# A change to a kernel

A Trainium2 kernel in raw Bass. Each change is traced through the code before it is run; then its result is given, and at the end why.

## The inputs

From the reference program:

~~~python
D_MODEL = 1024
BATCH = 1
SEQ = 256
DEPTH = 2
DEC_BATCH = 8
DEC_SEQ = 8
PAST_LEN = 1024
PAGE_SIZE = 128
BRANCH_W = 512
N_BRANCH = 4
A_HEADS = 4
A_DK = 128
A_DV = 128
B_HEADS = 8
B_Q_RANK = 384
B_KV_RANK = 256
B_NOPE = 64
B_ROPE = 32
B_VDIM = 64
C_CH = 512
C_WIDTH = 31
D_HEADS = 4
D_DK = 128
D_DV = 128
FFN_HIDDEN = -(-8 * D_MODEL // (3 * 256)) * 256
CHUNK = 128
Q_BLOCK = 128
ROPE_BASE = 10000.0
LN_EPS = 1e-5
RMS_EPS = 1e-6
DEEPNORM_ALPHA = (2 * DEPTH) ** 0.25
DEEPNORM_BETA = (8 * DEPTH) ** -0.25
CACHE_W = B_KV_RANK + B_ROPE
IN_SIZES = (A_HEADS * A_DK, A_HEADS * A_DK, A_HEADS * A_DV, A_HEADS * A_DV, A_HEADS, A_HEADS,
            B_Q_RANK, B_KV_RANK, B_ROPE,
            2 * C_CH,
            D_HEADS * D_DK, D_HEADS * D_DK, D_HEADS * D_DV, D_HEADS * D_DV,
            N_BRANCH * D_MODEL)
IN_OFFSETS = tuple(int(o) for o in np.cumsum(IN_SIZES)[:-1])
N_IN = int(sum(IN_SIZES))
A_F_OFFSET = IN_OFFSETS[4]
~~~

The reference program's inputs, by name, type and shape:

~~~text
x_prompt: float32 [1, 256, 1024]
x_sample: float32 [8, 8, 1024]
cache_mla: float32 [2, 80, 128, 288]
state_mlstm_C: float32 [2, 8, 4, 128, 128]
state_mlstm_n: float32 [2, 8, 4, 128]
state_mlstm_m: float32 [2, 8, 4]
state_conv: float32 [2, 8, 30, 512]
state_ret: float32 [2, 8, 4, 128, 128]
page_table: int32 [8, 8]
c_prompt: float32 [1, 1024]
c_sample: float32 [8, 1024]
w_ada: float32 [2, 1024, 6144]
b_ada: float32 [2, 6144]
w_in: float32 [2, 1024, 9896]
b_in: float32 [2, 9896]
mla_q_norm: float32 [2, 384]
mla_w_uq: float32 [2, 384, 768]
mla_kv_norm: float32 [2, 256]
mla_w_uk: float32 [2, 256, 8, 64]
mla_w_uv: float32 [2, 256, 8, 64]
conv_w: float32 [2, 31, 512]
conv_b: float32 [2, 512]
conv_ln_g: float32 [2, 512]
conv_ln_b: float32 [2, 512]
w_branch: float32 [2, 4, 512, 1024]
w_out: float32 [2, 1024, 1024]
ln1_g: float32 [2, 1024]
ln1_b: float32 [2, 1024]
w_ffn1: float32 [2, 1024, 2816]
w_ffn3: float32 [2, 1024, 2816]
w_ffn2: float32 [2, 2816, 1024]
ln2_g: float32 [2, 1024]
ln2_b: float32 [2, 1024]
~~~

## The kernel

This version passes the check below. Parts that the changes do not touch are left out, as marked.

~~~python
from contextlib import ExitStack
import numpy as np
import concourse.bass as bass
from concourse import mybir
from concourse.alu_op_type import AluOpType as ALU
F32 = mybir.dt.float32
F32R = mybir.dt.float32r
I32 = mybir.dt.int32
ACT = mybir.ActivationFunctionType
AX = mybir.AxisListType.X
P = 128
D_MODEL, SEQ, DEPTH, NB, TS, PAST, PAGE = 1024, 256, 2, 8, 8, 1024, 128
NS = NB * TS
T = SEQ + NS
KC = D_MODEL // P
# ... lines 16 to 20 left out
FT = HID // P
# ... lines 22 to 30 left out
SAMP = slice(SEQ, T)
# ... lines 32 to 40 left out
BLOCKS = ([("ada", a) for a in range(8)] + [("in", "small", "kv0"), ("in", "kv1", "bq0"), ("in", "bq1", "bq2")]
          + [("in", "ao0", "ao1"), ("uq",), ("uk",), ("ukT",)] + [("in", f"{x}{i}", f"{x}{i + 1}") for x, i in A_STREAM]
          + [("in", f"cg{j}", f"ca{j}") for j in range(4)]
          + [("in", f"{x}{i}", f"{x}{i + 1}") for x in ("dk", "dq", "dv", "dg") for i in (0, 2)])
for _n in GATE_ORDER[:2]:
# ... lines 46 to 56 stand in the diff
SLOT_START = []
for _slot in SLOTS:
    SLOT_START.append(len(BLOCKS))
    for _u in _slot:
        BLOCKS += [("in", f"g{_u[1]}_{_u[2]}", f"g{_u[1]}_{_u[2] + 1}") if _u[0] == "gate" else _u]
BLOCKS += [("branch", 1, 0), ("branch", 1, 4)]
# ... lines 63 to 68 stand in the diff
BIAS = {n: 48 + i for i, n in enumerate(TILES)}
SM = {}
_at = 48 + len(TILES)
for _n, _w in (("qn", 3), ("kvn", 2), ("cb", 4), ("clg", 4), ("clb", 4), ("ln1g", 8), ("ln1b", 8), ("ln2g", 8), ("ln2b", 8), ("cw", 4 * CW)):
    SM[_n] = _at
    _at += _w
NSM = _at
def tile_columns(name):
# ... lines 77 to 80 left out
    if name[0] == "g":
        n, i = name[1:].split("_")
        return [(0, OFF["gates"] + D_MODEL * int(n) + P * int(i), P)]
    return [(0, OFF[name[:2]] + P * int(name[2]), P)]
def constants():
    f = np.float32
    c = {}
    c["ident"] = np.eye(P, dtype=f)
# ... lines 89 to 145 left out
class Counts:
    def __init__(self, nc, ctx, known):
        self.nc, self.ctx, self.known = nc, ctx, known
        self.sems, self.value, self.total = {}, {}, {}
        self.waited, self.last = {}, {}
    def sem(self, name):
        if name not in self.sems:
            self.sems[name] = self.ctx.enter_context(self.nc.semaphore(name))
        return self.sems[name]
    def ev(self, name, label, by=1):
        self.total[name] = self.total.get(name, 0) + by
        assert (name, label) not in self.value, (name, label)
        self.value[name, label] = self.total[name]
        self.last[name.split("_")[0]] = (name, self.total[name])
        return self.sem(name), by
    def at(self, name, label):
        return self.sem(name), self.known[name, label] if self.known else 1
def decoder_program(nc, a, known):
    ctx = ExitStack()
    with ctx:
        place = {}
        def sb(name, shape, dt=F32):
            place[name] = nc.sbuf_base
            return ctx.enter_context(nc.sbuf_tensor(name, shape, dt))
        def over(name, shape, where, start=0):
            return nc.alloc_sbuf_tensor_at(name, shape, F32R, offset=place[where] + 4 * start)
        C = Counts(nc, ctx, known)
        ev, at = C.ev, C.at
# ... lines 174 to 178 left out
        const = sb("const", [P, NCONST])
# ... lines 180 to 182 left out
        ident, ones = cs("ident"), cs("ones")
        smallw = sb("smallw", [P, NSM])
        def sw(name, i=0, n=1):
            o = (SM[name] if name in SM else BIAS[name]) + i
            return smallw[:, o:o + n]
        x = sb("x", [P, KC, T])
        u = sb("u", [P, KC, T])
        acc = sb("acc", [P, KC, T])
        ring = sb("ring", [P, RING, 2048])
        y = sb("y", [P, 4, 4, T])
        q96 = sb("q96", [P, BH, T])
# ... lines 194 to 200 stand in the diff
        gsum = q96
        qpes = sb("qpes", [P, NB, NS])
        wuv = sb("wuv", [P, 2, BH * VD])
        gt = sb("gt", [P, 4, T])
        tmp = sb("tmp", [P, 2, T])
        std = sb("std", [P, T])
        stats = sb("stats", [P, 128])
        pages = sb("pages", [1, NB * NPG], I32)
        arena = sb("arena", [P, 17600])
        used = [0]
        def part(n, shape, names, rows=P, start=None):
            o = used[0] if start is None else start
            v = arena[:, o:o + n].rearrange(f"p ({names}) -> p {names}", **shape) if shape else arena[:, o:o + n]
# ... lines 214 to 240 left out
        olat = part(2 * KVR, dict(r=2, f=KVR), "r f")
        olatT = part(2 * BH * NS, dict(c=2, h=BH, t=NS), "c h t")
        assert place["q96"] == place["y"] + 4 * 16 * T and place["qabs"] == place["q96"] + 4 * BH * T
# ... lines 244 to 249 stand in the diff
        pp = accf[:, 1024:1536].rearrange("p (r f) -> p r f", r=2)
        ppT = accf[:, 1536:2304].rearrange("p (r f) -> p r f", r=2)
        yf = y[:].rearrange("p n k t -> p (n k t)")
# ... lines 253 to 256 left out
        growk = sb("growk", [4, 2, T])
        m0 = sb("m0", [4, NB])
        mout = sb("mout", [4, 9])
        col4 = sb("col4", [P, 3, 100])
        wint = sb("wint", [P, H, NS])
        cnp = vm[:].rearrange("p h t -> p (h t)")[:, 0:H * W].rearrange("p (h d) -> p h d", h=H)
        zps = [ctx.enter_context(nc.psum_tensor(f"zps{i}", [P, 512], F32)) for i in range(3)]
        mps = [ctx.enter_context(nc.psum_tensor(f"mps{i}", [P, 512], F32)) for i in range(5)]
        banks = {}
        FIRST_FFN = BLOCKS.index(("ffn", 0))
        def ffn_done(q):
            if q < FT:
                return "pe_z", ("f3", q)
# ... lines 270 to 276 stand in the diff
                sp.dma_start(const[:], a["consts"]).then_inc(pre["pre_dma"], 16)
                sp.dma_start(x[:], a["x"]).then_inc(pre["pre_dma"], 16)
                sp.dma_start(mod[:, 0:KC, :], a["c"]).then_inc(pre["pre_dma"], 16)
                sp.dma_start(pages[:], a["pages"]).then_inc(pre["pre_dma"], 16)
                sp.wait_ge(pre["pre_dma"], 64)
            @block.scalar
            def _(act):
# ... lines 284 to 289 stand in the diff
                block_end = {}
                @block.tensor
                def _(pe):
                    zi, mi, bi, turned = [0], [0], [0], [0]
                    zfree, mfree = [None] * 3, [None] * 5
                    def bank(kind, name, freed_by):
                        i, frees, tiles = (zi, zfree, zps) if kind == "z" else (mi, mfree, mps)
                        n = i[0] % len(tiles)
                        i[0] += 1
                        if frees[n]:
                            pe.wait_ge(*at(*frees[n]))
                        frees[n] = freed_by
                        banks[name] = tiles[n]
                        return tiles[n]
                    def weights(want):
                        n = bi[0]
                        assert BLOCKS[n] == want, (BLOCKS[n], want)
                        bi[0] += 1
                        pe.wait_ge(C.sem(f"w_landed{n % RING}"), 16 * (n // RING + 1))
                        return n, ring[:, n % RING, :]
                    def group(kind, name, freed_by, mms, out=None):
                        ps = bank(kind, name, freed_by)
                        o = ps[:, 0:T] if out is None else out(ps)
                        for i, (l, r) in enumerate(mms):
                            last = nc.tensor.matmul(o, l, r, start=i == 0, stop=i == len(mms) - 1)
                        last.then_inc(*ev("pe_" + kind, name))
                    uk = [u[:, k, :] for k in range(KC)]
                    def in_tiles(names, free, first=False, between=None):
                        n, w = weights(("in",) + names)
                        for j, name in enumerate(names):
                            if between and j == 1:
                                between()
                            ps = bank("z", name, free[j])
# ... lines 323 to 327 left out
                            last.then_inc(*ev("pe_z", name))
                        block_end[n] = ("pe_z", names[-1])
                    def ada(a0, a1, through=True):
                        def turn(i):
# ... lines 332 to 344 stand in the diff
                        if through:
                            turn(a1 - 1)
                    ada(0, 8)
                    in_tiles(("small", "kv0"), [("dve_s", "kr"), ("act_b", ("sq", 0))], first=True)
# ... lines 349 to 351 left out
                    group("m", "kr_swap", ("dve_b", "kr t2"), [(cs("swapB")[64:96, 64:96], krz[64:96, :])], lambda ps: ps[64:96, 0:T])
                    pe.wait_ge(*at("act_b", ("sq", 1)))
                    group("m", "rms_kv", ("act_b", "std kv"), [(ones, sq5[:, k, :]) for k in range(2)])
                    def rms_bq():
                        pe.wait_ge(*at("act_b", ("sq", 4)))
                        group("m", "rms_bq", ("act_b", "std bq"), [(ones, sq5[:, k, :]) for k in range(2, 5)])
# ... lines 358 to 361 left out
                    for j in range(6):
                        src = [(w[:, (3 * j + k) * P:(3 * j + k + 1) * P] if 3 * j + k < 16 else
                                w2[:, 1024 + (3 * j + k - 16) * P:1024 + (3 * j + k - 15) * P], bqz[:, k, :]) for k in range(3)]
                        group("z", ("uq", j), ("dve_q", ("odd", j)) if j < 4 else ("act_q", ("qr", j - 4)), src)
                    block_end[n] = ("pe_z", ("uq", 5))
                    pe.wait_ge(*at("dve_b", ("ckv", 1)))
                    ps = bank("m", "ckvT", ("act_q", "ckvtok"))
                    for c in range(2):
                        last = nc.tensor.transpose(ps[0:NS, c * P:(c + 1) * P], ckv[:, c, SAMP], ident)
# ... lines 371 to 384 left out
                    for c in range(2):
# ... lines 386 to 389 left out
                        last.then_inc(*ev("pe_z", ("qa", c)))
# ... lines 391 to 496 left out
                    def gate_columns():
                        pe.wait_ge(*at("dve_g", "r4"))
                        pe.wait_ge(*at("pool_z", "r4"))
                        for t, (t0, tn) in enumerate(TOK):
                            ps = bank("m", ("g4T", t), ("act_g", ("exp", t)))
                            nc.tensor.transpose(ps[0:tn, 0:100], r4[0:100, t0:t0 + tn], ident[0:100, 0:100]).then_inc(*ev("pe_m", ("g4T", t)))
# ... lines 503 to 544 left out
                    def gate(n, i):
                        in_tiles((f"g{n}_{i}", f"g{n}_{i + 1}"), [("act_gt", (n, i)), ("act_gt", (n, i + 1))])
                    def branch(n, half):
                        k, w = weights(("branch", n, half))
                        pe.wait_ge(*at(*{0: ("dve_ay", 2), 2: ("act_cy", 3), 3: ("dve_dy", 2), 1: ("act_s", "ys")}[n]))
# ... lines 550 to 578 left out
                    def sample_turn(b):
# ... lines 580 to 585 left out
                        nc.tensor.transpose(ps[0:NS, 0:NS], pb[0:NS, b % 2, PAST:PAST + NS], ident[0:NS, 0:NS]).then_inc(*ev("pe_m", ("snT", b)))
# ... lines 587 to 646 left out
                    branch(1, 0)
                    branch(1, 4)
                    def mean_part(which, k):
                        if k == 0:
                            bank("m", ("mean", which), ("dve_r", ("mu", which, KC - 1)))
                        pe.wait_ge(*at("dve_r", ("r", which, k)))
                        nc.tensor.matmul(banks["mean", which][:, 0:T], ones, u[:, k, :], start=k == 0, stop=False)
                    def norm_sums(which, filler1, filler2):
                        ps = banks["mean", which]
                        pe.wait_ge(*at("dve_r", ("r", which, KC - 1)))
# ... lines 657 to 659 left out
                        if filler1:
                            ada(*filler1)
                        ps = bank("m", ("var", which), ("act_n", ("std", which)))
                        for k in range(KC):
                            pe.wait_ge(*at("act_n", ("sq", which, k)))
                            last = nc.tensor.matmul(ps[:, 0:T], ones, acc[:, k, :], start=k == 0, stop=k == KC - 1)
                        last.then_inc(*ev("pe_m", ("var", which)))
                        if filler2:
# ... lines 668 to 677 stand in the diff
                    norm_sums(1, (18, 20), (20, 24))
                    def ffn_weights(q):
                        assert BLOCKS[bi[0]] == (("ffn", q) if q < FT else ("ffn2", q - FT))
# ... lines 681 to 683 left out
                    def three(ps, hi, lo, k, xh, xl, start, stop):
                        o, cols = ps[:, 0:T], slice(k * P, (k + 1) * P)
                        nc.tensor.matmul(o, hi[:, cols], xh, start=start, stop=False)
                        nc.tensor.matmul(o, hi[:, cols], xl, start=False, stop=False)
                        return nc.tensor.matmul(o, lo[:, cols], xh, start=False, stop=stop)
                    for j in range(FT):
                        hi, lo = ffn_weights(j)
                        for i in range(2):
                            name = (("f1", "f3")[i], j)
                            ps = bank("z", name, ("act_f", j) if i == 0 else ("dve_f", ("h", j)))
                            if i == 1:
                                pe.wait_ge(*at("pool_w", j))
                            for k in range(KC):
                                if j == 0 and i == 0:
                                    pe.wait_ge(*at("dve_x", k))
                                last = three(ps, hi, lo, i * KC + k, xhi[:, k, :], xlo[:, k, :], k == 0, k == KC - 1)
                            last.then_inc(*ev("pe_z", name))
                    pe.wait_ge(*at("dve_f", FT - 1))
                    for d in range(KC):
                        ps = bank("z", ("fo", d), ("dve_r", ("g", 2, d)))
                        for j in range(FT):
                            i = d * FT + j
                            if i % 16 == 0:
                                hi, lo = ffn_weights(FT + i // 16)
# ... lines 708 to 710 left out
                            if j == FT - 1:
                                last.then_inc(*ev("pe_z", ("fo", d)))
                            elif i % 16 == 15:
                                last.then_inc(*ev("pe_z", ("ffn2", i // 16)))
# ... lines 715 to 719 left out
                def _(sp):
# ... lines 721 to 725 left out
                    sp.dma_start(smallw[:], of(dram("small"), "p f")).then_inc(C.sem("in_small"), 16)
                    def load_block(n):
                        if n >= RING and n - RING < FIRST_FFN:
                            sp.wait_ge(*at(*block_end[n - RING]))
                        elif n >= RING:
                            sp.wait_ge(*at("dve_w", n - RING - FIRST_FFN))
                            sp.wait_ge(*at("pool_w", n - RING - FIRST_FFN))
                        src = a["wpack"][lay, n:n + 1, :, :].rearrange("l n p f -> (l n p) f")
                        sp.dma_start(ring[:, n % RING, :], src).then_inc(C.sem(f"w_landed{n % RING}"), 16)
                    def load_pages(b):
                        r = b % 2
                        if b >= 2:
                            sp.wait_ge(*at("pe_m", ("so", b - 2)))
                        else:
                            sp.wait_ge(*at("dve_dc", (NB - 1, 3)))
                            sp.wait_ge(*at("dve_dy", 2))
# ... lines 742 to 749 left out
                    for n in range(NBLK):
# ... lines 751 to 779 left out
                        if BLOCKS[n] == ("branch", 2, 4):
                            sp.wait_ge(*at("act_dc", 1))
                            sp.dma_start(of(dram("o_ret_p"), "p h d"), cnp[:, :, 0:P]).then_inc(C.sem("out_state_d"), 16)
                            sp.wait_ge(*at("dve_dc", (NB - 1, 3)))
# ... lines 784 to 787 left out
                        for b in range(2, NB):
                            if n == SLOT_START[b - 1] + RING - 1:
# ... lines 790 to 799 left out
                @block.scalar
                def _(act):
                    act.wait_ge(C.sem("in_small"), 16)
                    def go(sem, label, out, in_, func, **kw):
                        in_turn(act, "act")
                        return nc.scalar.activation(out, in_, func, **kw).then_inc(*ev(sem, label))
                    def z(name):
                        act.wait_ge(*at("pe_z", name))
# ... lines 808 to 810 left out
                        return banks[name]
                    def ada(a0, a1):
                        for i in range(a0, a1):
# ... lines 814 to 820 stand in the diff
                        go("act_b", ("z", i), ckv[:, i, :] if i < 2 else bqz[:, i - 2, :], ps[:, 0:T], ACT.Identity, bias=sw(name))
                        go("act_b", ("sq", i), sq5[:, i, :], ps[:, 0:T], ACT.Square, bias=sw(name))
                    go("act_b", "std kv", std[:], m("rms_kv")[:, 0:T], ACT.Sqrt, bias=cs("eps")[:, 1:2], scale=1.0 / KVR)
                    go("act_b", "std bq", tmp[:, 0, :], m("rms_bq")[:, 0:T], ACT.Sqrt, bias=cs("eps")[:, 1:2], scale=1.0 / QR)
                    for h in (0, 1):
                        go("act_a", ("ao", h), y[:, 0, h, :], z(f"ao{h}")[:, 0:T], ACT.Sigmoid, bias=sw(f"ao{h}"))
                    for j in range(4):
                        go("act_q", ("even", j), q96[0:64, 2 * j, :], z(("uq", j))[0:64, 0:T], ACT.Copy)
                    for r in range(2):
                        go("act_q", ("qr", r), qr[:, r, :], z(("uq", 4 + r))[:, 0:T], ACT.Copy)
                    go("act_q", "ckvtok", ckvtok[0:NS, :], m("ckvT")[0:NS, 0:KVR], ACT.Copy)
                    for j in range(4):
                        go("act_q", ("keven", j), k96[0:64, 2 * j, :], z(("kn", j))[0:64, 0:SEQ], ACT.Copy)
                    for t in range(2):
                        go("act_q", ("vlat", t), vlat[:, t, :], z(("vt", t))[:, :], ACT.Copy)
# ... lines 836 to 844 left out
                    def prompt_turned(h):
                        if h >= 2:
                            act.wait_ge(*at("pe_m", ("po", h - 2)))
                        go("act_pa", ("ppT", h, 0), ppT[:, h % 2, 0:P], m(("ppT", h, 0))[:, 0:P], ACT.Copy)
                        go("act_pa", ("ppT", h, 1), ppT[:, h % 2, P:3 * P], m(("ppT", h, 1))[:, 0:2 * P], ACT.Copy)
# ... lines 850 to 852 left out
                    act.wait_ge(*at("pe_z", ("uq", 5)))
# ... lines 854 to 923 left out
                    def gates(n, half, count=4):
                        for i in range(half, half + count):
                            if n == GATE_ORDER[3]:
                                dst = acc[:, i, :]
                            else:
                                k = gate_seq.index((n, i))
                                dst = gt[:, k % 4, :]
                                if k >= 4:
                                    act.wait_ge(*at("dve_br", gate_seq[k - 4]))
# ... lines 933 to 965 left out
                    def sample_turned(b):
                        if b >= 2:
                            act.wait_ge(*at("pe_m", ("so", b - 2)))
                        go("act_s", ("pT", b), pT[:, b % 2, 0:512], m(("sT", b))[:, :], ACT.Copy)
                    def sample_back(b):
                        ps = m(("soT", b))
                        go("act_s", ("oT", b), olatT[:, :, :, b * TS:(b + 1) * TS], ps[:, 0:2 * NS].rearrange("p (c h t) -> p c h t", c=2, h=BH), ACT.Copy)
                    def slot(b):
                        for kind, *which in SLOTS[b]:
                            if kind == "gate":
# ... lines 976 to 981 stand in the diff
                        if b >= 1:
                            sample_turned(b - 1)
                        sample_exp(b)
                        slot(b)
                    sample_back(NB - 2)
                    sample_turned(NB - 1)
# ... lines 988 to 993 stand in the diff
                        for k in range(KC):
                            act.wait_ge(*at("dve_r", ("mu", which, k)))
                            nc.scalar.activation(acc[:, k, :], u[:, k, :], ACT.Square).then_inc(*ev("act_n", ("sq", which, k)))
                        go("act_n", ("std", which), std[:], m(("var", which))[:, 0:T], ACT.Sqrt, bias=cs("eps")[:, 0:1], scale=1.0 / D_MODEL)
                        for k in range(KC):
                            act.wait_ge(*at("dve_r", ("xn", which, k)))
                            nc.scalar.activation(x[:, k, :], u[:, k, :], ACT.Identity, bias=sw(f"ln{which}b", k)).then_inc(*ev("act_n", ("x", which, k)))
                        if filler2:
                            ada(*filler2)
                    def split(q):
                        n = FIRST_FFN + q
                        act.wait_ge(C.sem(f"w_landed{n % RING}"), 16 * (n // RING + 1))
                        if q >= 2:
                            act.wait_ge(*at(*ffn_done(q - 2)))
                        elif q == 0:
                            act.wait_ge(*at("pe_z", ("br", 1, 7)))
                        else:
                            act.wait_ge(*at("pe_z", ("wo", 7)))
                        for i in range(2):
                            go("act_w", (q, i), whi[q % 2][:, i * 1024:(i + 1) * 1024], ring[:, n % RING, i * 1024:(i + 1) * 1024], ACT.Copy)
                    norm(1, (18, 20), (20, 22))
                    for k in range(KC):
                        if k == KC // 2:
                            split(0)
                            ada(22, 24)
                        act.wait_ge(*at("dve_u2", ("p", k)))
                        go("act_x", k, xhi[:, k, :], acc[:, k, :], ACT.Copy)
                    for j in range(FT):
# ... lines 1022 to 1026 left out
                        go("act_h", j, hhi[:, j, :], tmp[:, j % 2, :], ACT.Copy)
# ... lines 1028 to 1030 left out
                @block.vector
                def _(dve):
                    dve.wait_ge(C.sem("in_small"), 16)
                    def V():
                        in_turn(dve, "dve")
                        return nc.vector
                    def z(name):
                        dve.wait_ge(*at("pe_z", name))
                        return banks[name]
                    def m(name):
                        dve.wait_ge(*at("pe_m", name))
                        return banks[name]
                    def bc(ap, shape):
                        return ap.to_broadcast(shape)
# ... lines 1045 to 1050 stand in the diff
                    def modulate(sem, dst, sh, sc):
                        V().tensor_scalar_add(mod[:, sc:sc + 8, :], mod[:, sc:sc + 8, :], 1.0).then_inc(*ev(sem, "sc"))
                        dve.wait_ge(*at(sem, "sc"))
                        def per_batch(o):
                            return mod[:, o:o + 8, 1:9].rearrange("p k (b t) -> p k b t", t=1).to_broadcast([P, KC, NB, TS])
# ... lines 1056 to 1058 left out
                        V().tensor_tensor(ds, ds, per_batch(sh), ALU.add).then_inc(*ev(sem, "s2"))
                        for k in range(KC):
                            V().tensor_scalar(dst[:, k, 0:SEQ], x[:, k, 0:SEQ], mod[:, sc + k, 0:1], mod[:, sh + k, 0:1], ALU.mult,
                                            ALU.add).then_inc(*ev(sem, ("p", k)))
                    ada(0, 8)
                    dve.wait_ge(*at("dve_mod", 7))
# ... lines 1065 to 1075 left out
                    V().tensor_tensor(kpe[64:96, :], kpe[64:96, :], krz[64:96, :], ALU.add).then_inc(*ev("dve_b", "kpe"))
# ... lines 1077 to 1092 left out
                    for r in range(2):
# ... lines 1094 to 1098 left out
                        for i in range(4):
                            V().tensor_tensor(q96[64:96, 4 * r + i, :], tmp[32 * i:32 * i + 32, 0, :], tmp[32 * i:32 * i + 32, 1, :],
                                            ALU.add).then_inc(*ev("dve_q", ("rot", r, i)))
# ... lines 1102 to 1114 left out
                    V().scalar_tensor_tensor(out=lf, in0=g7, scalar=0.0, in1=grow[:, 3, :], op0=ALU.min, op1=ALU.subtract).then_inc(*ev("dve_g", "lf"))
                    dve.wait_ge(*at("dve_g", "lf"))
                    V().tensor_tensor_scan(grow[:, 2, :], cs("reset")[0:4, :], lf, 0.0, ALU.mult, ALU.add).then_inc(*ev("dve_g", "b"))
# ... lines 1118 to 1122 left out
                    V().tensor_tensor(mout[:, 1:9], first, m0[:], ALU.add).then_inc(*ev("dve_g", "lf m0"))
# ... lines 1124 to 1127 left out
                    V().tensor_tensor_scan(g7, grow[:, 3, :], grow[:, 4, :], 0.0, ALU.add, ALU.max).then_inc(*ev("dve_g", "m"))
# ... lines 1129 to 1131 left out
                    V().tensor_tensor(growk[:, 0, :], grow[:, 2, :], g7, ALU.subtract).then_inc(*ev("dve_g", "b-m"))
                    dve.wait_ge(*at("dve_g", "b-m"))
                    V().tensor_tensor(growk[:, 1, SAMP].rearrange("p (b t) -> p b t", b=NB), growk[:, 0, SAMP].rearrange("p (b t) -> p b t", b=NB),
                                    m0[:].rearrange("p (b t) -> p b t", t=1).to_broadcast([4, NB, TS]), ALU.add).then_inc(*ev("dve_g", "b-m+m0"))
                    dve.wait_ge(*at("pool_z", "r4"))
                    V().tensor_tensor(grow[:, 3, :], grow[:, 0, :], grow[:, 2, :], ALU.subtract).then_inc(*ev("dve_g", "i-b"))
# ... lines 1138 to 1141 left out
                    V().tensor_tensor(r4[96:100, SAMP].rearrange("p (b t) -> p b t", b=NB), grow[:, 3, SAMP].rearrange("p (b t) -> p b t", b=NB),
                                    growk[:, 0, SEQ + TS - 1:T:TS].rearrange("p (b t) -> p b t", t=1).to_broadcast([4, NB, TS]),
                                    ALU.add).then_inc(*ev("dve_g", "r4"))
                    def prompt_max(h):
                        for i in range(2):
# ... lines 1147 to 1151 left out
                            V().tensor_tensor(pp[:, i, 0:n], m(("ps", h, i))[:, 0:n], cs("negP")[:, 256 - n:256], ALU.add).then_inc(*ev("dve_pa", ("s", h, i)))
# ... lines 1153 to 1162 left out
                    for i in range(BH):
                        xx, j = A_STREAM[i] if i < len(A_STREAM) else ("", 0)
                        if xx == "aq":
                            for h in (j, j + 1):
                                V().tensor_scalar(qm[:, h, :], z(f"aq{h}")[:, 0:T], sw(f"aq{h}"), QSCALE, ALU.add, ALU.mult).then_inc(*ev("dve_a", ("aq", h)))
# ... lines 1168 to 1172 left out
                    def conv_in(j):
# ... lines 1174 to 1179 left out
                        V().scalar_tensor_tensor(out=ucs[:, j, :, CW - 1:], in0=ps[:, SAMP].rearrange("p (b t) -> p b t", b=NB), scalar=sw(f"ca{j}"),
                                               in1=gt[:, j, SAMP].rearrange("p (b t) -> p b t", b=NB), op0=ALU.add, op1=ALU.mult).then_inc(*ev("dve_c", ("glu2", j)))
# ... lines 1182 to 1253 left out
                    def head_norm(X):
                        s = f"dve_{X}h"
                        for t, (t0, tn) in enumerate(TOK):
# ... lines 1257 to 1259 left out
                            for h in range(H):
                                V().tensor_scalar(hh[0:tn, t, h, :], hh[0:tn, t, h, :], stats[0:tn, 32 + 8 * t + 2 * h:33 + 8 * t + 2 * h],
                                                stats[0:tn, 64 + 4 * t + h:65 + 4 * t + h], ALU.subtract, ALU.mult).then_inc(*ev(s, ("n", t, h)))
# ... lines 1263 to 1299 left out
                    def rotate(x_, h):
# ... lines 1301 to 1307 left out
                        V().tensor_tensor(dst, dst, std[:], ALU.add).then_inc(*ev("dve_dk", (x_, h)))
# ... lines 1309 to 1311 left out
                    def taps(first, last):
                        for i in range(first, last):
# ... lines 1314 to 1316 left out
                            if k == 0:
                                dve.wait_ge(*at("dve_c", ("glu1", j)))
                                nc.vector.tensor_scalar(o, src, wk, sw("cb", j), ALU.mult, ALU.add).then_inc(*ev("dve_c", ("tap", j, k)))
                            else:
                                dve.wait_ge(*at("dve_c", ("tap", j, k - 1)))
                                nc.vector.scalar_tensor_tensor(out=o, in0=src, scalar=wk, in1=o, op0=ALU.mult, op1=ALU.add).then_inc(*ev("dve_c", ("tap", j, k)))
# ... lines 1323 to 1326 left out
                    def gated(n, half):
                        for i in range(4):
# ... lines 1329 to 1333 left out
                            if n == GATE_ORDER[0]:
                                V().tensor_tensor(gt[:, k, :], ps[:, 0:T], gt[:, k, :], ALU.mult).then_inc(*ev("dve_br", ("first", d)))
                                dve.wait_ge(*at("dve_br", ("first", d)))
                                V().tensor_copy(gsum[:, d, :], gt[:, k, :]).then_inc(*ev("dve_br", (n, d)))
                            else:
                                V().tensor_tensor(g, ps[:, 0:T], g, ALU.mult).then_inc(*ev("dve_br", ("t", n, d)))
                                dve.wait_ge(*at("dve_br", ("t", n, d)))
                                V().tensor_tensor(gsum[:, d, :], gsum[:, d, :], g, ALU.add).then_inc(*ev("dve_br", (n, d)))
# ... lines 1342 to 1348 left out
                    for j in range(4):
                        V().scalar_tensor_tensor(out=y[:, 2, j, :], in0=ps[:, 0:T], scalar=-1.0 / CCH, in1=y[:, 2, j, :], op0=ALU.mult,
                                               op1=ALU.add).then_inc(*ev("dve_c", ("mu", j)))
# ... lines 1352 to 1366 left out
                    def sample_max(b):
                        r = b % 2
                        s = stats[0:NS, :]
                        if b == 0:
                            dve.wait_ge(*at("dve_dc", (NB - 1, 3)))
                        if b >= 2:
                            dve.wait_ge(*at("pe_m", ("snT", b - 2)))
                        V().tensor_tensor(pb[0:NS, r, PAST:PAST + NS], m(("ss", b, 2))[0:NS, 0:NS], cs("negS")[0:NS, b * NS:(b + 1) * NS],
                                        ALU.add).then_inc(*ev("dve_s2", ("new", b)))
# ... lines 1376 to 1383 left out
                    def sample_turned(b):
                        r = b % 2
                        if b >= 2:
                            dve.wait_ge(*at("pe_m", ("so", b - 2)))
                        V().tensor_copy(pT[0:NS, r, 512:576], m(("snT", b))[0:NS, 0:NS]).then_inc(*ev("dve_s2", ("pnT", b)))
                    def sample_scaled(b):
# ... lines 1390 to 1398 left out
                        V().tensor_scalar_mul(olat[0:NS, r, :], m(("so", b))[0:NS, 0:KVR], s[:, 96 + r:97 + r]).then_inc(*ev("dve_s2", ("o", b)))
                    def slot(b):
                        for kind, *which in SLOTS[b]:
                            if kind == "branch":
                                gated(*which)
                            elif kind == "ada" and which[0] > 8:
                                ada(which[0] - 1, which[0])
# ... lines 1406 to 1410 left out
                            sample_scaled(b - 1)
                        slot(b)
                    sample_turned(NB - 1)
                    sample_scaled(NB - 1)
# ... lines 1415 to 1420 stand in the diff
                                for q in range(FT + 1, FFN_BLOCKS):
                                    if max(0, (16 * (q - FT - 1)) // FT) == d:
                                        split(q)
                            ps = z((name, d))
                            dve.wait_ge(*at("dve_mod", 11 if which == 1 else 23))
                            nc.vector.tensor_scalar_mul(tmp[:, d % 2, 0:SEQ], ps[:, 0:SEQ], mod[:, g + d, 0:1]).then_inc(*ev("dve_r", ("gp", which, d)))
                            nc.vector.tensor_tensor(tmp[:, d % 2, SAMP].rearrange("p (b t) -> p b t", b=NB), ps[:, SAMP].rearrange("p (b t) -> p b t", b=NB),
                                            mod[:, g + d, 1:9].rearrange("p (b t) -> p b t", t=1).to_broadcast([P, NB, TS]),
                                            ALU.mult).then_inc(*ev("dve_r", ("g", which, d)))
                            dve.wait_ge(*at("dve_r", ("g", which, d)))
                            V().scalar_tensor_tensor(out=u[:, d, :], in0=x[:, d, :], scalar=ALPHA, in1=tmp[:, d % 2, :], op0=ALU.mult,
                                                   op1=ALU.add).then_inc(*ev("dve_r", ("r", which, d)))
                    def norm(which, filler1, filler2):
                        ps = m(("mean", which))
                        for k in range(KC):
                            nc.vector.scalar_tensor_tensor(out=u[:, k, :], in0=ps[:, 0:T], scalar=-1.0 / D_MODEL, in1=u[:, k, :], op0=ALU.mult,
                                                   op1=ALU.add).then_inc(*ev("dve_r", ("mu", which, k)))
                        if filler1:
                            ada(filler1[0] - 1, filler1[1])
                        dve.wait_ge(*at("act_n", ("std", which)))
                        V().reciprocal(std[:], std[:]).then_inc(*ev("dve_r", ("rs", which)))
                        dve.wait_ge(*at("dve_r", ("rs", which)))
                        for k in range(KC):
                            nc.vector.scalar_tensor_tensor(out=u[:, k, :], in0=u[:, k, :], scalar=sw(f"ln{which}g", k), in1=std[:], op0=ALU.mult,
                                                   op1=ALU.mult).then_inc(*ev("dve_r", ("xn", which, k)))
                        if filler2:
                            ada(*filler2)
                    residual(1, "wo", 16, x)
                    norm(1, (18, 20), (20, 20))
                    def split(q):
                        dve.wait_ge(*at("act_w", (q, 0)))
                        V().tensor_tensor(wlo[q % 2][:, 0:1024], ring[:, (FIRST_FFN + q) % RING, 0:1024], whi[q % 2][:, 0:1024],
                                        ALU.subtract).then_inc(*ev("dve_w", q))
                    V().tensor_scalar_add(mod[:, 32:40, :], mod[:, 32:40, :], 1.0).then_inc(*ev("dve_u2", "sc"))
                    dve.wait_ge(*at("pe_m", ("var", 1)))
                    def x_low(k):
                        dve.wait_ge(*at("act_x", k))
                        V().tensor_tensor(xlo[:, k, :], acc[:, k, :], xhi[:, k, :], ALU.subtract).then_inc(*ev("dve_x", k))
                    for k in range(KC):
# ... lines 1460 to 1465 left out
                        V().tensor_scalar(acc[:, k, 0:SEQ], x[:, k, 0:SEQ], mod[:, 32 + k, 0:1], mod[:, 24 + k, 0:1], ALU.mult,
                                        ALU.add).then_inc(*ev("dve_u2", ("p1", k)))
                        dve.wait_ge(*at("dve_u2", ("s1", k)))
                        V().tensor_tensor(ds, ds, sh, ALU.add).then_inc(*ev("dve_u2", ("p", k)))
# ... lines 1470 to 1473 left out
                    for j in range(FT):
# ... lines 1475 to 1478 left out
                        V().tensor_tensor(hlo[:, j, :], tmp[:, j % 2, :], hhi[:, j, :], ALU.subtract).then_inc(*ev("dve_f", j))
# ... lines 1480 to 1482 left out
                def _(pool):
                    def G():
                        in_turn(pool, "pool")
                        return nc.gpsimd
                    G().memset(r4[:], 0.0).then_inc(*ev("pool_z", "r4"))
                    pool.wait_ge(*at("dve_b", "kpe"))
                    for h in range(BH):
                        G().tensor_copy(k96[64:96, h, :], kpe[64:96, 0:SEQ]).then_inc(*ev("pool_k", "kpe all" if h == BH - 1 else h))
                    G().memset(qz, 0.0).then_inc(*ev("pool_z", "qz"))
                    G().memset(vtok[:, :, :, P:W], 1.0).then_inc(*ev("pool_z", "ones"))
                    pool.wait_ge(*at("pe_m", ("po", BH - 1)))
                    G().memset(ucp[:, :, 0:CW - 1], 0.0).then_inc(*ev("pool_z", "hist"))
# ... lines 1495 to 1504 left out
                    def batch_keys(X):
                        pool.wait_ge(*at(f"pool_{X}k", 2))
                        for b in range(NB):
# ... lines 1508 to 1511 left out
                            G().tensor_scalar(kmb[0:NS, b % 2, :], ktok[0:NS, 2].rearrange("p h d -> p (h d)"), cs("batch")[0:NS, b:b + 1], None,
                                            ALU.mult).then_inc(*ev(f"pool_{X}m", b))
                    def mask(h):
                        pool.wait_ge(*at("act_aw", ("e2", h)))
                        G().tensor_tensor(eb[:, h % 2, 0:384], eb[:, h % 2, 0:384], cs("causal")[:, 0:384], ALU.mult).then_inc(*ev("pool_aw", ("e1", h)))
                        G().tensor_tensor(eb[0:NS, h % 2, 384:448], eb[0:NS, h % 2, 384:448], cs("causal")[0:NS, 384:448],
# ... lines 1518 to 1528 left out
                    for k in range(CW):
                        wk = smallw[:, SM["cw"]:SM["cw"] + 4 * CW].rearrange("p (j b k) -> p j b k", j=4, b=1)[:, :, :, k:k + 1]
# ... lines 1531 to 1533 left out
                        nc.gpsimd.tensor_tensor(prod, ucs[:, :, :, k:k + TS], wk.to_broadcast([P, 4, NB, TS]), ALU.mult).then_inc(*ev("pool_c", ("prod", k)))
                        pool.wait_ge(*at("pool_c", ("prod", k)))
                        if k == 0:
                            bias = smallw[:, SM["cb"]:SM["cb"] + 4].rearrange("p (j b k) -> p j b k", b=1, k=1).to_broadcast([P, 4, NB, TS])
                            nc.gpsimd.tensor_tensor(conv_s, prod, bias, ALU.add).then_inc(*ev("pool_c", ("sum", k)))
                        else:
                            pool.wait_ge(*at("pool_c", ("sum", k - 1)))
# ... lines 1541 to 1546 stand in the diff
                                        ALU.subtract).then_inc(*ev("pool_w", q))
            nc.all_engine_barrier()
            for s in C.sems.values():
                nc.gpsimd.sem_clear(s)
# ... lines 1551 to 1627 left out
def kernel(**inputs):
# ... lines 1629 to 1637 left out
    _, counted = build({})
# ... lines 1639 to 1653 left out
~~~

## The check

Each version is built for the chip and then run in the instruction-level simulator with its race detector on. The run must end, and the outputs must be finite and agree with the reference within bounds. A version can fail by a data race, a semaphore race, a deadlock, NaN or inf, wrong values, a read of memory that it has not written, or a refusal by the build. The simulator fills memory that was never written with NaN and refuses most reads of bytes that still belong to an earlier tile.

## Change 1, to the kernel above

~~~diff
--- before.py
+++ after.py
@@ -46,11 +46,11 @@
     for _h in (0, 4):
         BLOCKS += [("in", f"g{_n}_{_h}", f"g{_n}_{_h + 1}"), ("in", f"g{_n}_{_h + 2}", f"g{_n}_{_h + 3}"), ("branch", _n, _h)]
 SLOTS = [[("gate", 3, 0)],
-         [("gate", 3, 2), ("ada", 8), ("ada", 9)],
-         [("branch", 3, 0), ("ada", 10), ("ada", 11)],
-         [("gate", 3, 4), ("ada", 12), ("ada", 13)],
-         [("gate", 3, 6), ("ada", 14), ("ada", 15)],
-         [("branch", 3, 4), ("ada", 16), ("ada", 17)],
+         [("ada", 8), ("gate", 3, 2), ("ada", 9)],
+         [("ada", 10), ("branch", 3, 0), ("ada", 11)],
+         [("ada", 12), ("gate", 3, 4), ("ada", 13)],
+         [("ada", 14), ("gate", 3, 6), ("ada", 15)],
+         [("ada", 16), ("branch", 3, 4), ("ada", 17)],
          [("gate", 1, 0), ("gate", 1, 2)],
          [("gate", 1, 4)],
          [("gate", 1, 6)]]
@@ -63,6 +63,7 @@
 BLOCKS += [("out", i) for i in range(4)] + [("ada", a) for a in range(18, 24)]
 BLOCKS += [("ffn", j) for j in range(FT)] + [("ffn2", i) for i in range(11)]
 NBLK = len(BLOCKS)
+SPLIT = [("ada", a) for a in range(8, 18)] + [("out", i) for i in range(4)]
 RING = 3
 TILES = (["small", "kv0", "kv1", "bq0", "bq1", "bq2"] + [f"{x}{i}" for x in ("aq", "ak", "av", "ao", "ca", "cg", "dq", "dk", "dv", "dg") for i in range(4)]
          + [f"g{n}_{i}" for n in range(4) for i in range(8)])
@@ -194,7 +195,8 @@
         qabs = sb("qabs", [P, 2, NB, NS])
         mod = sb("mod", [P, 48, 9])
         siluc = sb("siluc", [P, KC, 9])
-        rowb = sb("rowb", [9, 2, 256])
+        c2 = sb("c2", [P, KC, 18], F32R)
+        rowb = sb("rowb", [18, 2, 256])
         ckv = sb("ckv", [P, 2, T])
         kpe = sb("kpe", [P, T])
         ckvtok = sb("ckvtok", [P, KVR])
@@ -244,6 +246,9 @@
         whi = [over(f"whi{i}", [P, 2048], "y", 4096 * i) for i in range(2)]
         wlo = [over(f"wlo{i}", [P, 2048], "y", 4096 * i + 2048) for i in range(2)]
         xhi, xlo = over("xhi", [P, KC, T], "u"), over("xlo", [P, KC, T], "acc")
+        whx = [over(f"whx{i}", [P, 1024], "arena", 15104 + 1024 * i) for i in range(2)]
+        wlx = over("wlx", [P, RING, 2048], "ring")
+        ghi, glo = over("ghi", [P, KC, T], "arena"), over("glo", [P, KC, T], "arena", KC * T)
         hhi, hlo = over("hhi", [P, FT, T], "arena"), over("hlo", [P, FT, T], "arena", FT * T)
         accf = acc[:].rearrange("p k t -> p (k t)")
         vlat = accf[:, 0:1024].rearrange("p (n f) -> p n f", n=2)
@@ -270,7 +275,7 @@
             d, j = divmod(16 * (q - FT) + 15, FT)
             return "pe_z", ("fo", d) if j == FT - 1 else ("ffn2", q - FT)
         FFN_BLOCKS = FT + 11
-        pre = {n: ctx.enter_context(nc.semaphore(n)) for n in ("pre_dma", "pre_act")}
+        pre = {n: ctx.enter_context(nc.semaphore(n)) for n in ("pre_dma", "pre_act", "pre_dve")}
         with nc.Block() as block:
             @block.sync
             def _(sp):
@@ -284,6 +289,13 @@
                 act.wait_ge(pre["pre_dma"], 64)
                 nc.scalar.activation(siluc[:], mod[:, 0:KC, :], ACT.Silu).then_inc(pre["pre_act"], 1)
                 act.wait_ge(pre["pre_act"], 1)
+                nc.scalar.activation(c2[:, :, 0:9], siluc[:], ACT.Copy).then_inc(pre["pre_act"], 1)
+                act.wait_ge(pre["pre_act"], 2)
+            @block.vector
+            def _(dve):
+                dve.wait_ge(pre["pre_act"], 2)
+                nc.vector.tensor_tensor(c2[:, :, 9:18], siluc[:], c2[:, :, 0:9], ALU.subtract).then_inc(pre["pre_dve"], 1)
+                dve.wait_ge(pre["pre_dve"], 1)
         nc.all_engine_barrier()
         with nc.Fori(0, DEPTH) as layer:
             with nc.Block() as block:
@@ -332,13 +344,24 @@
                             turned[0] = i + 1
                             pe.wait_ge(*at("act_mod", i))
                             ps = bank("m", ("adaT", i), ("dve_mod", i))
+                            r = 18 if ("ada", i) in SPLIT else 9
                             for j in range(2):
-                                last = nc.tensor.transpose(ps[:, 9 * j:9 * j + 9], rowb[0:9, i % 2, j * P:(j + 1) * P], ident[0:9, 0:9])
+                                last = nc.tensor.transpose(ps[:, r * j:r * j + r], rowb[0:r, i % 2, j * P:(j + 1) * P], ident[0:r, 0:r])
                             last.then_inc(*ev("pe_m", ("adaT", i)))
                         for i in range(a0, a1):
                             n, w = weights(("ada", i))
-                            group("z", ("ada", i), ("act_mod", i), [(siluc[:, k, :], w[:, k * 256:(k + 1) * 256]) for k in range(KC)],
-                                  lambda ps: ps[0:9, 0:256])
+                            if ("ada", i) in SPLIT:
+                                q, ps = SPLIT.index(("ada", i)), bank("z", ("ada", i), ("act_mod", i))
+                                for k in range(KC):
+                                    if k % 4 == 0:
+                                        pe.wait_ge(*at("pool_l", (q, k // 4)))
+                                    hi, lo = whx[k // 4][:, k % 4 * 256:(k % 4 + 1) * 256], wlx[:, n % RING, k * 256:(k + 1) * 256]
+                                    nc.tensor.matmul(ps[0:18, 0:256], c2[:, k, :], hi, start=k == 0, stop=False)
+                                    last = nc.tensor.matmul(ps[0:18, 0:256], c2[:, k, :], lo, start=False, stop=k == KC - 1)
+                                last.then_inc(*ev("pe_z", ("ada", i)))
+                            else:
+                                group("z", ("ada", i), ("act_mod", i), [(siluc[:, k, :], w[:, k * 256:(k + 1) * 256]) for k in range(KC)],
+                                      lambda ps: ps[0:9, 0:256])
                             block_end[n] = ("pe_z", ("ada", i))
                             if turned[0] < i:
                                 turn(i - 1)
@@ -668,10 +691,21 @@
                             ada(*filler2)
                     for i in range(4):
                         n, w = weights(("out", i))
-                        pe.wait_ge(*at("dve_br", (1, 7)))
+                        q = SPLIT.index(("out", i))
                         for j in range(2):
                             d = 2 * i + j
-                            group("z", ("wo", d), ("dve_r", ("g", 1, d)), [(w[:, (j * KC + k) * P:(j * KC + k + 1) * P], gsum[:, k, :]) for k in range(KC)])
+                            o = bank("z", ("wo", d), ("dve_r", ("g", 1, d)))[:, 0:T]
+                            pe.wait_ge(*at("act_hq", (q, j)))
+                            for k in range(KC):
+                                if d == 0:
+                                    pe.wait_ge(*at("dve_gl", k))
+                                nc.tensor.matmul(o, whx[j][:, k * P:(k + 1) * P], ghi[:, k, :], start=k == 0, stop=False)
+                                last = nc.tensor.matmul(o, whx[j][:, k * P:(k + 1) * P], glo[:, k, :], start=False, stop=False)
+                            last.then_inc(*ev("pe_h", (q, j)))
+                            pe.wait_ge(*at("pool_l", (q, j)))
+                            for k in range(KC):
+                                last = nc.tensor.matmul(o, wlx[:, n % RING, (j * KC + k) * P:(j * KC + k + 1) * P], ghi[:, k, :], start=False, stop=k == KC - 1)
+                            last.then_inc(*ev("pe_z", ("wo", d)))
                             if d >= 2:
                                 mean_part(1, d - 2)
                         block_end[n] = ("pe_z", ("wo", 2 * i + 1))
@@ -814,7 +848,20 @@
                             ps = z(("ada", i))
                             if i >= 2:
                                 act.wait_ge(*at("pe_m", ("adaT", i - 2)))
-                            go("act_mod", i, rowb[0:9, i % 2, :], ps[0:9, 0:256], ACT.Copy)
+                            r = 18 if ("ada", i) in SPLIT else 9
+                            go("act_mod", i, rowb[0:r, i % 2, :], ps[0:r, 0:256], ACT.Copy)
+                    def high(q):
+                        n = BLOCKS.index(SPLIT[q])
+                        act.wait_ge(C.sem(f"w_landed{n % RING}"), 16 * (n // RING + 1))
+                        if q == 0:
+                            act.wait_ge(*at("dve_dc", (NB - 1, 3)))
+                            act.wait_ge(*at("dve_dy", 2))
+                        elif SPLIT[q - 1][0] == "ada":
+                            act.wait_ge(*at("pe_z", SPLIT[q - 1]))
+                        for i in range(2):
+                            if q and SPLIT[q - 1][0] == "out":
+                                act.wait_ge(*at("pe_h", (q - 1, i)))
+                            go("act_hq", (q, i), whx[i][:], ring[:, n % RING, i * 1024:(i + 1) * 1024], ACT.Copy)
                     ada(0, 8)
                     for i, name in enumerate(("kv0", "kv1", "bq0", "bq1", "bq2")):
                         ps = z(name)
@@ -976,6 +1023,10 @@
                                 gates(*which, count=2)
                             elif kind == "ada":
                                 ada(which[0], which[0] + 1)
+                                if SPLIT[SPLIT.index((kind, which[0])) + 1][0] == "ada":
+                                    high(SPLIT.index((kind, which[0])) + 1)
+                        if b == 0:
+                            high(0)
                     for b in range(NB):
                         if b >= 2:
                             sample_back(b - 2)
@@ -988,6 +1039,14 @@
                     slot(NB)
                     sample_back(NB - 1)
                     go("act_s", "ys", y[:, 1, :, SAMP], m("ys")[:, 0:4 * NS].rearrange("p (j t) -> p j t", j=4), ACT.Copy)
+                    high(SPLIT.index(("out", 0)))
+                    for k in range(KC):
+                        act.wait_ge(*at("dve_br", (1, k)))
+                        if k == 0:
+                            act.wait_ge(*at("pe_m", ("so", NB - 1)))
+                        go("act_go", k, ghi[:, k, :], gsum[:, k, :], ACT.Copy)
+                    for i in range(1, 4):
+                        high(SPLIT.index(("out", i)))
                     def norm(which, filler1, filler2):
                         if filler1:
                             ada(*filler1)
@@ -1045,6 +1104,13 @@
                     def ada(a0, a1):
                         for i in range(a0, a1):
                             ps = m(("adaT", i))
+                            if ("ada", i) in SPLIT:
+                                both = ps[:, 0:36].rearrange("p (j s c) -> p j s c", j=2, s=2)
+                                to = mod[:, 2 * i:2 * i + 2, :]
+                                V().tensor_tensor(to, both[:, :, 0, :], smallw[:, 2 * i:2 * i + 2].rearrange("p (j c) -> p j c", c=1).to_broadcast([P, 2, 9]),
+                                                ALU.add).then_inc(*ev("dve_mod", ("high", i)))
+                                V().tensor_tensor(to, to, both[:, :, 1, :], ALU.add).then_inc(*ev("dve_mod", i))
+                                continue
                             V().tensor_tensor(mod[:, 2 * i:2 * i + 2, :], ps[:, 0:18].rearrange("p (j c) -> p j c", j=2),
                                             smallw[:, 2 * i:2 * i + 2].rearrange("p (j c) -> p j c", c=1).to_broadcast([P, 2, 9]),
                                             ALU.add).then_inc(*ev("dve_mod", i))
@@ -1415,6 +1481,9 @@
                     slot(NB)
                     gated(1, 0)
                     gated(1, 4)
+                    for k in range(KC):
+                        dve.wait_ge(*at("act_go", k))
+                        V().tensor_tensor(glo[:, k, :], gsum[:, k, :], ghi[:, k, :], ALU.subtract).then_inc(*ev("dve_gl", k))
                     def residual(which, name, g, src_x, split=None):
                         for d in range(KC):
                             if split:
@@ -1541,6 +1610,12 @@
                             nc.gpsimd.tensor_tensor(conv_s, conv_s, prod, ALU.add).then_inc(*ev("pool_c", ("sum", k)))
                     weigh_keys("d")
                     batch_keys("d")
+                    for q, which in enumerate(SPLIT):
+                        n = BLOCKS.index(which)
+                        for i in range(2):
+                            pool.wait_ge(*at("act_hq", (q, i)))
+                            half = slice(i * 1024, (i + 1) * 1024)
+                            G().tensor_tensor(wlx[:, n % RING, half], ring[:, n % RING, half], whx[i][:], ALU.subtract).then_inc(*ev("pool_l", (q, i)))
                     for q in range(FFN_BLOCKS):
                         pool.wait_ge(*at("act_w", (q, 1)))
                         G().tensor_tensor(wlo[q % 2][:, 1024:2048], ring[:, (FIRST_FFN + q) % RING, 1024:2048], whi[q % 2][:, 1024:2048],
~~~

### Trace

1. Hunks in order.
 - `SLOTS`: in five slots an ada block moves ahead of the gate or branch, giving patterns such as `ada 8, gate, ada 9`.
 - `SPLIT`: ada 8..17 (q=0..9), then out 0..3 (q=10..13).
 - `c2` [128,8,18] F32R is added; `rowb` goes from 9 to 18 rows.
 - `whx[0..1]` take arena floats 15104..17151, `wlx` lies over `ring`, and `ghi`/`glo` take arena 0..2559 and 2560..5119.
 - Prelude: semaphore `pre_dve`, an ACT copy and a DVE subtract into `c2`.
 - PE `ada`: two matmuls per k and 18-row transposes. PE out: hi part, `pe_h`, then lo part.
 - ACT: `high(q)` signals `act_hq`, and `act_go` writes `ghi`.
 - DVE: two adds per split ada, and `glo` with `dve_gl`.
 - Pool: 28 subtracts into `wlx`, signalling `pool_l`.

2. Space and bounds. `c2` adds 8*18*4 = 576 bytes. `rowb` keeps 2*256*4 = 2048 bytes per partition. The full total cannot be formed, and growth is small. `whx[1]` ends at 17152, below 17600. `hhi` and `hlo` end at 2*22*320 = 14080, below 15104. The old owners of 15104..17151 are in lines left out; `high(0)` waits for `dve_dc (7,3)` and `dve_dy 2`, but nothing more can be tested there.

3. Prelude. ACT writes `siluc` (`pre_act` 1), waits, writes `c2[:, :, 0:9]` (`pre_act` 2) and waits. DVE waits for 2, then reads both and writes columns 9..17, with its own wait for `pre_dve` 1. The barrier follows before PE uses `c2`. All 18 columns are written before PE's first read.

4. Shapes of a split ada. Stationary `c2[:, k, :]` is 128x18 and moving is 128x256, so the output is `ps[0:18, 0:256]`, 1 KiB in one bank. For k=0..3 `hi` is `whx[0]` columns 0..1023; for k=4..7 it is `whx[1]`. `lo` has columns k*256 of the slot. The transpose takes 18 rows with an 18x18 identity and gives columns 0..17 and 18..35. DVE's `p (j s c)` with s=2, c=9 selects high and low rows correctly. Both adds pass through `V()`, whose `in_turn` is in left-out lines; the Trainium skill requires a semaphore for a same-engine read-after-write, and nothing printed contradicts that `in_turn` gives one. Bank release is on `("dve_mod", i)`, the second add, so both PSUM reads are covered.

5. In-place `wlx`. Pool waits `act_hq (q,i)` before overwriting half i of the slot, so ACT's copy of that half is complete. PE reads the half only after `pool_l (q,i)`. The refill waits for `block_end`, which is `pe_z` of the ada or of the second wo tile; both follow both pool results. Closed by `pe.wait_ge(*at("pool_l", (q, k // 4)))` and its twin.

6. Can the new order deadlock? Slot 0 on ACT ends with `high(0)`, which needs ada 8 at ring block SS[1]; its load needs SS[1]-3 finished, which precedes slot 0's gate. In slot 1 ACT does `ada(8)`, `high(1)`, then gates. `high(1)` needs block SS[1]+2, whose ring predecessor SS[1]-1 is slot 0's gate, already finished by PE. In slot 2, ada 11 at SS[2]+2 needs ada 9 finished, which is earlier. A page load at that point waits for `so 1`, which by PE's slot order likely comes before this slot. `high(q+1)` comes after ACT's `ada` evacuation, so PE can turn the row. At the end, out 0 needs the last gate block, and out 3 needs wo 1, which needs `high(10)`, `pool_l` (10,0) and (10,1), and `ghi`/`glo`. No cycle is visible.

7. Turns. At ada 10, PE does turn 9 before the branch; DVE also does `ada(9,10)` before `gated(3,0)`. ada 17's turn remains for the filler: `ada(filler1[0] - 1, ...)` covers 17. The order agrees.

8. `ghi`/`glo` over arena 0..5119. ACT waits `dve_br (1,k)` and, at k=0, `so 7`; earlier ACT consumed `soT 7` and `ys`, so PE reads of `olat` and `olatT` are complete. DVE waits `act_go k` before `glo`. PE waits `dve_gl k` at d=0, which implies `act_go k`. `gsum` is later overlaid by split 1, which waits wo 7, itself after these reads. No fault shown.

9. Reuse of `whx` between ada blocks. Each buffer has two readers, PE and Pool. For q=1 ACT waits `pe_z ("ada",8)`. PE finished that group only after `pool_l (0,0)` and `(0,1)`, so Pool's reads of both buffers are complete transitively. The same holds at q=5, and at q=10 through ada 17. Closed.

10. Does this hold between out blocks? For q=11, ACT runs `act.wait_ge(*at("pe_h", (q - 1, i)))` and then writes `whx[i][:]`. With i=0 this is `pe_h (10,0)`. PE issues: wait `act_hq (10,0)`, 16 hi matmuls, `last.then_inc(*ev("pe_h", (q, j)))`, and only then `pe.wait_ge(*at("pool_l", (q, j)))`. So `pe_h (10,0)` implies PE has finished reading `whx[0]` but says nothing about Pool's `G().tensor_tensor(wlx..., ring..., whx[i][:], ALU.subtract)` for (10,0).

11. Another path for that ordering? `act_go` waits only DVE and PE events of branch 1. The landing of out 1 waits on branch (1,0). DVE's `glo` waits ACT. None derives from `pool_l (10,0)`. ACT's own chain is ACT-only.
 - i=1: `pe_h (10,1)` follows PE's wait on `pool_l (10,0)`, not `(10,1)`, so Pool's read of `whx[1]` is likewise unordered.
 - q=12, i=0: `pe_h (11,0)` follows `pool_l (10,1)` but not `(11,0)`. In this steady case Pool and PE start together from `act_hq (11,0)`: Pool subtracts 1024 two-input elements, about 2.6 cycles each at 1.2 GHz or about 2.2 µs by the Trainium skill on GPSIMD, while PE runs 16 matmuls of 320 columns, of similar length. ACT may overwrite while Pool reads.
 - q=13 repeats it.
 The write and the read touch the same 4 KiB per partition with no semaphore path.

12. Remaining places. The wo bank accumulates with `start` only at the first hi matmul and `stop` at the last lo matmul; the mid-group `pe_h` reads nothing. `w_landed` is waited by ACT at an exact count, and the next load to that slot depends on PE, hence on ACT, so the count cannot run past it. Pool's operands are all SBUF.

13. Weighing. The ada handover is sound. The out handover releases `whx[i]` on `pe_h` alone, leaving Pool's read unordered with ACT's next write, on every one of three handovers. A detector that follows semaphore order should report it whatever the timing; only a detector judging by actual overlap might let it through. The forecast is a data race on `whx`.

Verdict before the run: it fails with a data race (chance of passing: 8 in 100).

### Result

The version failed with a data race.

~~~text
RaceCondition: Single-core race (core 0)
WRITE(whx0_55) without proper synchronization with prior op READ(whx0_55) which is Pool instruction #130, but this WRITE is only synchronized with Pool instructions through #129.
Prior Instruction I-11033 :  PL TensorTensor wait:S[pool_l]>=20 out=[dt.float32r@wlx_57_set+4096:[[6144, 128], [1, 1024]]] in=[dt.float32@ring_set+4096:[[6144, 128], [1, 1024]], dt.float32r@whx0_55_set:[[1024, 128], [1, 1024]]] op=AluOpType.subtract  update:S[pool_l]++1
Current Instruction I-7632 : ACT Activation wait:S[act_go]>=8 out=[dt.float32r@whx0_55_set:[[1024, 128], [1, 1024]]] in=[dt.float32@ring_set:[[6144, 128], [1, 1024]], 0, 1, 0] func=ActivationFunctionType.Copy  update:S[act_hq]++1
~~~

## Trying a fix

Step 10 found this, and step 11 its twins. Pool #130, the reader of `whx0`, is `pool_l (10,0)`, raising the count from 20; the ACT write is `act_hq (11,0)`. The repair must order ACT after that increment for both halves of q=11 to 13, so it belongs in `high`.

~~~diff
--- before.py
+++ after.py
@@ -862,4 +862,5 @@
                             if q and SPLIT[q - 1][0] == "out":
                                 act.wait_ge(*at("pe_h", (q - 1, i)))
+                                act.wait_ge(*at("pool_l", (q - 1, i)))
                             go("act_hq", (q, i), whx[i][:], ring[:, n % RING, i * 1024:(i + 1) * 1024], ACT.Copy)
                     ada(0, 8)
~~~

Each overwrite of `whx[i]` now follows both readers, PE through `pe_h` and Pool through `pool_l`. Pool needs only `act_hq (q - 1, i)`, which ACT has already issued, so no cycle arises. Later `pool_l` increments follow the counted ones on Pool, and no space changes. The remaining risk is a second fault hidden so far: old owners of the arena ranges in left-out lines, or values in the first full run. Chance of passing: 85 in 100.

The patched version passed the check.

The pass confirms that the added wait cures the race in the simulator; the patched version was not run on a chip. It adds no order beyond the handover, and gives up only the overlap of ACT's copy with Pool's subtract of the same half. Waiting for the previous block's `pe_z` of `wo` would also do, with more order. "Pool needs only `act_hq (q - 1, i)`" is false: `G()` calls `in_turn` too.

## Why change 1 failed

Every reader must have finished before a buffer is rewritten; the Trainium skill's overview says engines are ordered only by semaphores. Before the change the out weights had one reader, PE, straight from `ring`, and `block_end` guarded the refill. The change gave `whx[i]` two readers, PE and Pool, and between out blocks `high` waited for PE alone.

A chip could be harmed: if ACT's copy lands during Pool's read, `wlx` becomes old weights minus new high parts. Whether the timing loses there is not run.

The trace in hindsight. The verdict before the run was right. Steps 10 and 11 decided it, and the missing order they name holds. Step 11's remark that Pool and PE start together from `act_hq (11,0)` is not given by the code: PE must also have issued the matmuls of `wo` 1 first, so Pool may start earlier.

Recounted: 28 subtracts, 576 bytes for `c2`, 14080 for `hhi` and `hlo`, 1024 * 2.6 / 1.2 GHz or about 2.2 µs.

Among what rested on left-out lines: step 2 (old owners of the arena range), step 4 (`in_turn`), and step 6 on `so 1`, where PE's slot order is not printed. The pass of the patched version settles these for the simulator. Step 9's ada handover stands: the patched version passed with it unchanged.

To carry over. When a change gives a reused SBUF buffer readers on two engines, check that the writer's wait covers each reader. A signal raised between two stages, as `pe_h` is before PE's wait on `pool_l`, carries only its engine's own work up to that point and what that engine had waited for by then.
